# A change to a kernel

A Trainium2 kernel in Tile for eight cores. Each change is traced through the code before it is run; then its result is given, and at the end why.

## The inputs

From the reference program:

~~~python
D_MODEL = 1024
BATCH = 1
SEQ = 512
DEPTH = 2
N_META = 16
EXPAND = 2
D_INNER = EXPAND * D_MODEL
N_A = DEPTH // 2
N_B = DEPTH - N_A
GLA_HEADS = 4
GLA_DK_TOTAL = D_INNER // 2
GLA_HEAD_K = GLA_DK_TOTAL // GLA_HEADS
GLA_HEAD_V = D_INNER // GLA_HEADS
GLA_GATE_RANK = 16
GLA_GATE_NORMALIZER = 16.0
GLA_CHUNK = 16
GLA_IN_COLS = 2 * GLA_DK_TOTAL + D_INNER + GLA_GATE_RANK + D_INNER
FOX_HEADS = 16
FOX_HEAD_DIM = D_INNER // FOX_HEADS
FOX_BLOCK = 128
FOX_IN_COLS = 2 * D_INNER
KV_COLS = 2 * D_INNER + FOX_HEADS
RMS_EPS = 1e-6
NEG_INF = -1e30
kernel_name = "gla_fox_yoco_meta_hybrid"
_drawn_inputs = setup_float32
def setup_float32(seed: int = 0) -> dict:
    key = jax.random.key(0)
    ks = jax.random.split(key, 16)
    f32 = jnp.float32
    nrm = lambda k, shape, scale: jax.random.normal(k, shape, f32) * scale
    return {
        "x": nrm(ks[0], (BATCH, SEQ, D_MODEL), 1.0),
        "meta_tokens": nrm(ks[1], (N_META, D_MODEL), 1.0),
        "norm_g": 1.0 + nrm(ks[2], (DEPTH, D_MODEL), 0.02),
        "gla_w_in": nrm(ks[3], (N_A, D_MODEL, GLA_IN_COLS), D_MODEL ** -0.5),
        "gla_w_gate_up": nrm(ks[4], (N_A, GLA_GATE_RANK, GLA_DK_TOTAL), GLA_GATE_RANK ** -0.5),
        "gla_b_gate": nrm(ks[5], (N_A, GLA_DK_TOTAL), 0.02),
        "gla_head_norm_g": 1.0 + nrm(ks[6], (N_A, GLA_HEAD_V), 0.02),
        "gla_w_out": nrm(ks[7], (N_A, D_INNER, D_MODEL), 0.5 * D_INNER ** -0.5),
        "kv_norm_g": 1.0 + nrm(ks[8], (D_MODEL,), 0.02),
        "fox_w_kv": nrm(ks[9], (D_MODEL, KV_COLS), D_MODEL ** -0.5),
        "fox_b_forget": nrm(ks[10], (FOX_HEADS,), 0.02),
        "fox_w_in": nrm(ks[11], (N_B, D_MODEL, FOX_IN_COLS), D_MODEL ** -0.5),
        "fox_w_out": nrm(ks[12], (N_B, D_INNER, D_MODEL), 0.5 * D_INNER ** -0.5),
        "final_norm_g": 1.0 + nrm(ks[13], (D_MODEL,), 0.02),
    }
def setup_float32(seed=0):
    import zlib
    import numpy as np
    out = dict(_drawn_inputs(seed))
    spreads = {}
    factors = {'norm_g': 4.274,
     'gla_b_gate': 8.0,
     'gla_head_norm_g': 8.0,
     'kv_norm_g': 8.0,
     'fox_b_forget': 8.0,
     'final_norm_g': 2.746}
    for name, (base, spread) in spreads.items():
        noise = np.random.default_rng([zlib.crc32(name.encode()), seed]).standard_normal(out[name].shape)
        drawn = base * np.exp(spread * noise) if base else spread * noise
        out[name] = __import__('jax').numpy.asarray(drawn.astype(out[name].dtype))
    for name, factor in factors.items():
        out[name] = (out[name] * factor).astype(out[name].dtype)
    return out
def setup_inputs():
    return {k: jnp.asarray(v).astype(jnp.bfloat16) for k, v in setup_float32(0).items()}
~~~

## The kernel

This version passes the check below. Parts that the changes do not touch are left out, as marked.

~~~python
from contextlib import ExitStack
import numpy as np
import ml_dtypes
import concourse.bass as bass
import concourse.tile as tile
from concourse import mybir
ACT = mybir.ActivationFunctionType
ALU = mybir.AluOpType
BF = mybir.dt.bfloat16
F16 = mybir.dt.float16
F32 = mybir.dt.float32
U16 = mybir.dt.uint16
L = 528
HALF = 264
N = 88
M = 11
EPS = 1e-6
ALL8 = ("core_a", "core_b", "hbm")
HEAD4 = ("core_a", "core_b")
def input_shard_spec():
    return {
        "gla_w_gate_up": (None, None, HEAD4),
        "gla_b_gate": (None, HEAD4),
        "gla_w_out": (None, HEAD4, None),
        "fox_b_forget": (ALL8,),
        "fox_w_out": (None, ALL8, None),
    }
QI, QD, QL32, QL64 = 0, N, 2 * N, 2 * N + 32
KD, KL64, KL32 = 2 * N + 56, 3 * N + 56, 3 * N + 120
ETOT = 3 * N + 152
# ... lines 31 to 47 left out
def _pack(parts, dt):
    off, cols, o = {}, [], 0
    for k, v in parts.items():
        off[k] = (o, v.shape[1])
        o += v.shape[1]
        cols.append(v)
    return off, np.concatenate(cols, 1).astype(dt)
def _consts16():
    te, trem = _tables()
    a = np.arange(N)
    tri = (np.arange(128)[:, None] <= a[None, :]).astype(np.float64)
    return _pack({"te": te, "trem": trem, "id": np.eye(128), "tri": tri}, np.float16)
def _constsbf():
    neg = np.where(np.arange(N)[None, :] > np.arange(128)[:, None], 1e30, 0.0)
    return np.concatenate([np.eye(128), neg], 1).astype(ml_dtypes.bfloat16)
def _half_table():
    t = np.zeros((2, 128, N + 1))
    a = np.arange(N)
    t[1, a, a] = 1.0
    t[0, a[16:], a[16:]] = 1.0
    t[0, N + np.arange(16), np.arange(16)] = 1.0
    t[1, :, N] = 1.0
    return t.reshape(256, N + 1).astype(np.float16)
def _own_table():
    t = np.zeros((8, 128, 2 * M))
    m = np.arange(M)
    for c in range(8):
        t[c, c * M + m, m] = 1.0
        t[c, N + m, M + m] = 1.0
    return t.reshape(1024, 2 * M).astype(ml_dtypes.bfloat16)
def _sel_table():
    t = np.zeros((128, 2 * N))
    p = np.arange(N)
    t[8 + p % 8, p] = 1.0
    t[p[:, None], N + p[None, :]] = p[:, None] // 8 == p[None, :] // 8
    return t.astype(ml_dtypes.bfloat16)
class Plan:
    HOP = 0.17
    def __init__(self, arrivals, resources, fill):
        self.fill = fill
        self.window = 0.25
        self.lean = {"ACT": 0.0, "DVE": 0.0, "POOL": 0.0}
        self.free = {}
        self.time = dict(arrivals)
        self.res = {k: [0.0] * n for k, n in resources.items()}
        self.chains = []
    def add(self, gen, prio, after=0.0):
        self.chains.append([list(prio), gen, after, None, next(gen), (after, None)])
    def start(self, chain):
        engs, durs, deps, acq, rel, sig = chain[4]
        low = 0.0
        base, on = chain[5] if "^" in deps else chain[2:4]
        for d in deps:
            if d == "^":
                continue
            if d.lstrip("?") not in self.time:
                return None
            if d[0] == "?":
                continue
            low = max(low, self.time[d] + self.HOP)
        need = {}
        for a in acq:
            need[a] = need.get(a, 0) + 1
        for a, n in need.items():
            if len(self.res[a]) < n:
                return None
            low = max(low, sorted(self.res[a])[n - 1] + self.HOP)
        best = None
        for eng, dur in zip(engs, durs):
            t = base + (self.HOP if on not in (None, eng) else 0.03 if eng == "PE" else 0.12)
            t = max(t, self.free.get(eng, 0.0), low)
            cost = t + dur + (self.lean[eng] if len(engs) > 1 else 0.0)
            if best is None or cost < best[0]:
                best = (cost, t, eng, dur)
        return best[1:]
    def run(self):
        while self.chains:
            cand = [(self.start(c), i) for i, c in enumerate(self.chains)]
            cand = [(x, i) for x, i in cand if x is not None]
            assert cand, [c[4] for c in self.chains]
            first = min(x[0] for x, i in cand)
            (t, eng, dur), i = min(((x, i) for x, i in cand if x[0] <= first + self.window),
                                   key=lambda x: (self.chains[x[1]][0][0], x[0][0]))
            c = self.chains[i]
            engs, durs, deps, acq, rel, sig = c[4]
            if eng == "PE":
                self.fill(t - self.free.get(eng, 0.0))
            end = t + dur
            self.free[eng] = end
            for a in acq:
                self.res[a].sort()
                self.res[a].pop(0)
            for a in rel:
                a, _, lag = a.partition("@")
                self.res[a].append(end + float(lag or 0))
            for a in sig:
                a, _, lag = a.partition("@")
                self.time[a] = end + float(lag or 0)
            if "^" not in deps:
                c[5] = (c[2], c[3])
            if "^" not in deps or end >= c[2]:
                c[2], c[3] = end, eng
            if len(c[0]) > 1:
                c[0].pop(0)
            try:
                c[4] = c[1].send(eng)
            except StopIteration:
                self.chains.pop(i)
def step(eng, dur, deps="", acq="", rel="", sig=""):
    durs = dur if isinstance(dur, tuple) else (dur,)
    return eng.split("/"), durs, deps.split(), acq.split(), rel.split(), sig.split()
ORDER = []
AFTER = []
SLACK = (0.25, 0.0)
def pe(cols):
    return cols / 1950.0
def kernel(tc, ins, outs):
    nc = tc.nc
    out = outs[0]
    V, S, T, G = nc.vector, nc.scalar, nc.tensor, nc.gpsimd
    S.preload_act_table_set("natural_log_exp_and_others")
    o16, c16 = _consts16()
    d16 = nc.inline_tensor(c16, name="c16")
    dbf = nc.inline_tensor(_constsbf(), name="cbf")
    dhalf = nc.inline_tensor(_half_table(), name="chalf")
    dsel = nc.inline_tensor(_sel_table(), name="csel")
    down = nc.inline_tensor(_own_table(), name="cown")
    with ExitStack() as ctx:
        P = ctx.enter_context(tc.sbuf_pool(name="persist", bufs=1))
        W = ctx.enter_context(tc.sbuf_pool(name="work", bufs=2))
        PS = ctx.enter_context(tc.psum_pool(name="ps", bufs=1))
        def bank(shape, dt=F32):
            return PS.tile(shape, dt, tag="mm", name="mm", bufs=7)
        cid = nc.sync.partition_id()
        head = cid // 2
        half = cid % 2
        xin = ins["x"]
        def q_sync(dst, src):
            nc.sync.dma_start(out=dst, in_=src)
        def wload(dst, src):
            nc.sync.dma_start(out=dst, in_=src.rearrange("(k p) c -> p k c", p=128))
        xt = [P.tile([N + 16, 1024], BF, name="x0"), P.tile([N, 1024], BF, name="x1"), P.tile([N, 1024], BF, name="x2")]
        S.dma_start(out=xt[0][N:N + 16, :], in_=ins["meta_tokens"][:, :])
        q_sync(xt[0][16:N, :], xin[0, bass.ds(half * 264, 72), :])
        q_sync(xt[0][0:16, :], xin[0, bass.ds(half * 248, 16), :])
        gw = ins["gla_w_in"]
        wk = P.tile([128, 8, 256], BF, name="wk", tag="wk")
        wq = P.tile([128, 8, 256], BF, name="wq", tag="wq")
        wv = P.tile([128, 8, 512], BF, name="wv", tag="wv")
        wr = P.tile([128, 8, 512], BF, name="wr", tag="wr")
        wg = P.tile([128, 8, 16], BF, name="wg")
        rows1 = P.tile([16, 128], BF, name="rows1")
        rows = P.tile([20, 128], BF, name="rows")
        kbf = P.tile([128, 128 + N], BF, name="kbf")
        hsel = P.tile([128, N + 1], F16, name="hsel")
        k16 = P.tile([128, c16.shape[1]], F16, name="k16")
        wup = P.tile([17, 256], BF, name="wup")
        S.dma_start(out=rows1[:], in_=ins["norm_g"][:, :].flatten().rearrange("(k p) -> k p", p=128))
        S.dma_start(out=wup[0:16, :], in_=ins["gla_w_gate_up"][0, :, :])
        S.dma_start(out=wg[:], in_=gw[0, :, 4096:4112].rearrange("(k p) c -> p k c", p=128))
        G.dma_start(out=kbf[:], in_=dbf[:, :])
        G.dma_start(out=wup[16:17, :], in_=ins["gla_b_gate"][:, :])
        q_sync(hsel[:], dhalf[bass.ds(half * 128, 128), :])
        q_sync(xt[1][:], xin[0, bass.ds(half * 264 + 72, N), :])
        wload(wk[:], gw[0, :, bass.ds(head * 256 + 1024, 256)])
        q_sync(xt[2][:], xin[0, bass.ds(half * 264 + 160, N), :])
        wload(wv[:, :, 0:256], gw[0, :, bass.ds(head * 512 + 2048, 256)])
        q_sync(k16[:], d16[:, :])
        wload(wv[:, :, 256:512], gw[0, :, bass.ds(head * 512 + 2304, 256)])
        G.dma_start(out=rows[0:8, :], in_=ins["kv_norm_g"][:].rearrange("(k p) -> k p", p=128))
        G.dma_start(out=rows[8:16, :], in_=ins["final_norm_g"][:].rearrange("(k p) -> k p", p=128))
        G.dma_start(out=rows[16:20, :], in_=ins["gla_head_norm_g"][:, :].flatten().rearrange("(k p) -> k p", p=128))
        wload(wq[:], gw[0, :, bass.ds(head * 256, 256)])
        wload(wr[:, 0:4], gw[0, 0:512, bass.ds(head * 512 + 4112, 512)])
        wload(wr[:, 4:8], gw[0, 512:1024, bass.ds(head * 512 + 4112, 512)])
        voff = cid * 256
        kvw, fw = ins["fox_w_kv"], ins["fox_w_in"]
        w2 = dict((nm, P.tile([128, 8, 256], BF, name="w2" + nm)) for nm in "kq")
        wload(w2["k"][:], kvw[:, bass.ds(voff, 256)])
        wload(w2["q"][:], fw[0, :, bass.ds(voff, 256)])
        w2["v"] = P.tile([128, 8, 258], BF, name="w2v")
        bf_row = P.tile([1, 2], BF, name="bf_row")
        q_sync(bf_row[:], ins["fox_b_forget"][:].rearrange("(o c) -> o c", o=1))
        wo1 = P.tile([128, 4, 1024], BF, name="wo1")
        nc.sync.dma_start(out=wo1[:], in_=ins["gla_w_out"][0, :, :].rearrange("(k p) c -> p k c", p=128))
        wload(w2["v"][:, :, 0:256], kvw[:, bass.ds(voff + 2048, 256)])
        with nc.allow_non_contiguous_dma(reason="two forget columns"):
            wload(w2["v"][:, :, 256:258], kvw[:, bass.ds(cid * 2 + 4096, 2)])
        xo = []
        osel = P.tile([128, 2 * M], BF, name="osel")
        ksel = P.tile([N, 2 * N], BF, name="ksel")
        wo2 = []
        def late_loads():
            yield step("SP", 2.4, "rs21", sig="xo@2.0 ksel@2.2")
            for j in range(2):
                xo.append(P.tile([N + M, 1024], BF, name="xo%d" % j, tag="xo%d" % j))
            xo.append(P.tile([N + M, 1024], BF, name="xo2"))
# ... lines 245 to 253 left out
            w = w2["r"] = P.tile([128, 8, 256], BF, name="w2r")
            wload(w[:], fw[0, :, bass.ds(voff + 2048, 256)])
            yield step("SP", 1.6, "rb00 rb01 rb10 rb11 rb20 rb21", sig="wo2@2.0")
            w = P.tile([128, 2, 1024], BF, name="wo2", tag="wo2")
            wo2.append(w)
            nc.sync.dma_start(out=w[:], in_=ins["fox_w_out"][0, :, :].rearrange("(k p) c -> p k c", p=128))
        def c16v(name, n=None, m=None):
            o, w = o16[name]
            return k16[0:(n or 128), o:o + (m or w)]
        id16 = c16v("id")
        idb = kbf[:, 0:128]
        negm = kbf[:, 128:128 + N]
        ones_bf = P.tile([128, 128], BF, name="ones_bf")
        V.memset(ones_bf[:], 1.0)
        warm = P.tile([128, 256], BF, name="warm")
        V.memset(warm[:], 1.0)
        ones_row = P.tile([1, 128], BF, name="ones_row")
        V.memset(ones_row[:], 1.0)
        epsc = P.tile([128, 1], F32, name="epsc")
        V.memset(epsc[:], EPS)
        epsy = P.tile([128, 1], F32, name="epsy")
        V.memset(epsy[:], EPS / 4096.0)
        wps = PS.tile([128, 512], F32, name="wps")
        def fill(gap):
            cols = int((gap - 0.1) * 1500)
            while cols >= 128:
                c = min(cols, 256)
                T.matmul(wps[:, 0:c], ones_bf[:], warm[:, 0:c], start=True, stop=True)
                cols -= c
        fill(1.3)
        gains = P.tile([128, 36], F32, name="gains")
# ... lines 285 to 287 left out
        ghead = P.tile([128, 4], F32, name="ghead")
        sflag = P.tile([128, 1], F32, name="sflag")
        V.tensor_copy(sflag[:], hsel[:, N:N + 1])
        ktl = []
        gtl = []
        for b in range(3):
            t = P.tile([128, 2, 5, N], BF, name="ktd%d" % b)
            G.memset(t[:], 0.0)
            ktl.append(t)
            t = P.tile([128, N], F16, name="gtx%d" % b)
            V.memset(t[:], 1.0)
            gtl.append(t)
        KT = P.tile([128, 2, L], F16, name="KT")
        QT = P.tile([128, 2, L], F16, name="QT")
        SR = P.tile([128, 2, L], F16, name="SR")
        xv = P.tile([128, 5, 8, N], F16, name="xv", tag="wv")
        XV = [xv[:, t] for t in range(5)] + [P.tile([128, 8, N], F16, name="xv5", tag="xw0")[:]]
        V2 = [P.tile([N, 256], F16, name="V2_%d" % t) for t in range(6)]
        FL = [P.tile([N, 2, 2], F16, name="FL%d" % t) for t in range(6)]
        CB = P.tile([128, 2, L], F32, name="CB", tag="wq")
        h1 = [P.tile([128, 2 * M, 8], F16, name="h1_%d" % j) for j in range(3)]
        rs1 = [P.tile([128, 8, 64], F16, name="rs1_%d" % i) for i in range(2)]
        rs2 = [P.tile([128, 8, 64], F16, name="rs2_%d" % i) for i in range(2)]
        ra = [P.tile([128, 8, 8 * M], F16, name="ra%d" % j) for j in range(3)]
        rb = [P.tile([128, 2, 8, 8, M], F16, name="rb%d" % j) for j in range(3)]
        rc = [P.tile([128, 8, 8 * M], F16, name="rc%d" % t) for t in range(6)]
        rd = [P.tile([N, 8, 128], BF, name="rd%d" % t) for t in range(6)]
# ... lines 315 to 317 left out
        def send(dst, src, sem, **kw):
            n = cc.remote_dma_broadcast_einops(dst, src, remote_sem=cc.sems[sem], **kw)
            cc.wait_inc(cc.sems[sem], n, acquire=[dst])
        def evac(eng, dst, src, scale=None):
            if eng == "ACT":
                if scale is None:
                    S.copy(dst, src)
                else:
                    S.activation(dst, src, ACT.Copy, scale=scale)
            elif scale is None:
                V.tensor_copy(dst, src)
            else:
                V.tensor_scalar_mul(dst, src, scale)
        def on(e):
            return G if e == "POOL" else V
        def rstd_from(dst, src, n, inv, eps=None):
            S.activation(dst, src, ACT.Ln, bias=epsc[0:n, :] if eps is None else eps, scale=inv)
            S.activation(dst, dst, ACT.Exp, bias=0.0, scale=-0.5)
        def silu(dst, rp, shape, width, sig, gain=None):
            yield step("DVE", 0.07 + width * 1.04e-3, acq="sil", rel="ps")
            rcl = W.tile([128] + shape, F16, name="sil_r")
# ... lines 339 to 341 left out
            e = W.tile([128] + shape, F32, name="sil_e")
# ... lines 343 to 346 left out
            sg = W.tile([128] + shape, F16, name="sil_s")
# ... lines 348 to 356 left out
        B = [dict() for _ in range(3)]
        def more_gains():
            yield step("PE", 0.12, "rows", acq="ps")
            gps2 = bank([128, 20], BF)
            T.transpose(gps2[:], rows[:], idb[0:20, 0:20])
            yield step("DVE", 0.18, rel="ps", sig="gains")
            V.tensor_copy(gains[:, 16:36], gps2[:])
            V.tensor_scalar_mul(ghead[:], gains[:, 32:36], 1.0 / 64.0)
        bfb = P.tile([N, 2], F32, name="bfb")
        def bias():
            yield step("PE", 0.1, "bfr", acq="ps")
            bp = bank([N, 2])
            T.matmul(bp[:], ones_row[:, 0:N], bf_row[:], start=True, stop=True)
            yield step("DVE", 0.07, rel="ps", sig="bfb")
            V.tensor_copy(bfb[:], bp[:])
        pick = [("hsel", hsel[0:N + 16, 0:N]), ("kbf", idb[0:N, 0:N])]
        def prep0(b):
            d = B[b]
# ... lines 375 to 382 left out
            xw = d["xw"] = P.tile([128, 8, N], F16, name="xw%d" % b, tag="xw%d" % b)
            for a in range(2):
                e = yield step("ACT/DVE" if a else "DVE", (0.86, 0.43) if a else 0.43, "kbf" + " ^" * a, rel="ps", sig="xw%d" % b if a else "")
                g = gains[:, a * 4:a * 4 + 4]
                if e == "ACT":
# ... lines 388 to 391 left out
        def norm0(b):
            d = B[b]
            n = N if b else N + 16
            junk = W.tile([n, 1024], BF, name="junk", tag="z")
            rs = P.tile([n, 1], F32, name="xrs%d" % b)
            rq = P.tile([n, 1], F32, name="xrq%d" % b)
# ... lines 398 to 405 left out
            dg = P.tile([n, N], F16, name="dg%d" % b)
# ... lines 407 to 411 left out
            rn = d["rn"] = P.tile([128, N], F16, name="rn%d" % b)
            evac(e, rn[:], bp[:])
            e = yield step("DVE/POOL", (0.46, 1.5), "xw%d" % b, sig="xn%d" % b)
            d["xn"] = P.tile([128, 8, N], F16, name="xn%d" % b)
            on(e).tensor_mul(d["xn"][:], d["xw"][:], rn[:].unsqueeze(1).broadcast_to([128, 8, N]))
        def prep(b):
            d = B[b]
            rows_n = N
            junk = W.tile([N + 16, 1024], BF, name="junk", tag="z")
            rs = P.tile([N, 1], F32, name="xrs%d" % b)
            rq = P.tile([N, 1], F32, name="xrq%d" % b)
# ... lines 423 to 428 left out
            rstd_from(rs[0:rows_n, :], rs[0:rows_n, :], rows_n, 1.0 / 1024.0, rq[0:rows_n, :])
            yield step("DVE", 0.15, "kbf")
            dg = P.tile([N, N], F16, name="dg%d" % b)
            V.tensor_scalar_mul(dg[:], idb[0:N, 0:N], rs[:])
            xn = P.tile([128, 8, N], F16, name="xn%d" % b)
# ... lines 434 to 445 left out
        def gate(b):
            d = B[b]
            yield step("PE", 0.37, ("xn%d wg" if b > 1 else "xw%d wg") % b, acq="ps")
            xn = d["xn"] if b > 1 else d["xw"]
            gp = bank([16, N])
            for k in range(8):
                T.matmul(gp[:], wg[:, k, :], xn[:, k, :], start=k == 0, stop=k == 7)
            gt = gtl[b]
            if b > 1:
                e = yield step("ACT/DVE", (0.13, 0.16), rel="ps")
                evac(e, gt[0:16, :], gp[:])
            else:
                yield step("DVE", 0.16, "rn%d" % b, rel="ps")
                V.tensor_mul(gt[0:16, :], gp[:], d["rn"][0:16, :])
            yield step("PE", 0.14, "wup", acq="ps")
            lg = bank([N, 256])
            T.matmul(lg[:], gt[0:17, :], wup[:], start=True, stop=True)
            yield step("ACT", 0.27)
            ab = P.tile([N, 256], F32, name="ab%d" % b)
# ... lines 465 to 470 left out
            la = P.tile([N, 256], F16, name="la%d" % b)
            V.scalar_tensor_tensor(la[:], lg[:], 0.0, ab[:], op0=ALU.min, op1=ALU.subtract)
            d["la"] = la
        def kk(b):
            d = B[b]
            yield step("PE", pe(16 * N), ("xn%d wk" if b > 1 else "xw%d wk") % b, acq="ps")
            xn = d["xn"] if b > 1 else d["xw"]
            kp = bank([128, 2, N])
            for c in range(2):
                for k in range(8):
                    T.matmul(kp[:, c, :], wk[:, k, c * 128:(c + 1) * 128], xn[:, k, :], start=k == 0, stop=k == 7)
            e = yield step("ACT/DVE" if b > 1 else "DVE", (0.2, 0.25) if b > 1 else 0.25, "" if b > 1 else "rn%d" % b, rel="ps", sig="ks%d" % b)
            ks = P.tile([128, 2, N], F16, name="ks%d" % b)
# ... lines 484 to 488 left out
        def vv(b):
            d = B[b]
            yield step("PE", pe(16 * N), "xn%d wv0" % b, acq="ps")
            vp = bank([128, 4, N])
            for c in range(4):
                if c == 2:
                    yield step("PE", pe(16 * N), "wv1")
                for k in range(8):
                    T.matmul(vp[:, c, :], wv[:, k, c * 128:(c + 1) * 128], d["xn"][:, k, :], start=k == 0, stop=k == 7)
            e = yield step("ACT/DVE", (0.36, 0.44), rel="ps")
            vt = W.tile([128, 4, N], F16, name="vt", tag="u")
            evac(e, vt[:], vp[:], 1.0 / 16.0)
            yield step("PE", 0.28, "k16", acq="ps")
            vq = bank([N, 512], F16)
            for c in range(4):
                T.transpose(vq[:, c * 128:(c + 1) * 128], vt[:, c, :], id16)
            e = yield step("ACT/DVE", (0.48, 0.33), rel="ps", sig="vs%d" % b)
            vs = P.tile([N, 512], F16, name="vs%d" % b)
            evac(e, vs[:], vq[:])
            d["vs"] = vs
        def rem(b):
            d = B[b]
            yield step("PE", 0.3, "la%d ks%d k16" % (b, b), acq="ps ps ps")
            la, ks = d["la"], d["ks"]
            er = bank([N, 256])
# ... lines 514 to 519 left out
            for i in range(2):
                T.matmul(dps[:, i:i + 1], la[:, i * 128:(i + 1) * 128], k16[0:N, oe:oe + 1], start=True, stop=True)
            yield step("ACT", 0.27, acq="ers", rel="ps")
            ers = W.tile([N, 256], F32, name="ers")
            S.activation(ers[:], er[:], ACT.Exp)
            yield step("DVE", 0.34, rel="ps ers", sig="kr%d" % b)
            kr = P.tile([N, 256], F16, name="kr%d" % b)
# ... lines 527 to 529 left out
            dec = P.tile([128, 2], F32, name="dec%d" % b)
            S.activation(dec[:], dps[:], ACT.Exp)
            d["dec"] = dec
        def state(b):
# ... lines 534 to 540 left out
            st = P.tile([128, 2, 512], F16, name="st%d" % b)
# ... lines 542 to 550 left out
        def handoff(i):
            yield step("POOL", 0.1, "st2%d" % i, sig="rs1%d@0.85" % i)
            send(rs1[i][:], B[2]["st"][:, i, :].rearrange("p (r f) -> p r f", f=64), i, rearrange="R p S f -> S p R f")
            s2 = P.tile([128, 1024], F16, name="s2_%d" % i, tag="xo%d" % i)[:, 0:512].rearrange("p (h s f) -> p h s f", h=4, s=2)
            ev = rs1[i][:].rearrange("p (h s) f -> p h s f", s=2)[:, :, 0, :]
            for s in range(2):
                e = yield step("ACT/DVE", (0.32, 0.14), "rs1%d" % i + " ^" * s)
                evac(e, s2[:, :, s, :], ev)
            yield step("POOL", 0.1, sig="rs2%d@0.85" % i)
            send(rs2[i][:], s2.rearrange("p h s f -> p (h s) f"), 20 + i, rearrange="R p S f -> S p R f")
        def carry(b):
            yield step("DVE", 0.13, "dec%d" % (b - 1) + (" sc1" if b == 2 else ""), sig="sc%d" % b)
            sc = P.tile([128, 2], F32, name="sc%d" % b)
            if b == 1:
                V.tensor_scalar_mul(sc[:], B[0]["dec"][:], sflag[:])
            else:
                V.tensor_mul(sc[:], B[1]["sc"][:], B[1]["dec"][:])
            B[b]["sc"] = sc
        def qq(b):
            d = B[b]
            yield step("PE", pe(16 * N), "xn%d wq" % b, acq="ps")
            qp = bank([128, 2, N])
            for c in range(2):
                for k in range(8):
                    T.matmul(qp[:, c, :], wq[:, k, c * 128:(c + 1) * 128], d["xn"][:, k, :], start=k == 0, stop=k == 7)
            e = yield step("ACT/DVE", (0.2, 0.25), rel="ps", sig="q%d" % b)
            q = P.tile([128, 2, N], F16, name="qs%d" % b)
            evac(e, q[:], qp[:])
            d["q"] = q
        def ee(b):
            d = B[b]
            yield step("PE", pe(2 * ETOT), "la%d k16" % b, acq="ps ps")
            es = P.tile([128, 2, ETOT], F32, name="es%d" % b)
            d["es"] = es
            oe = o16["te"][0]
            eps_ = []
            for i in range(2):
                et = bank([128, ETOT])
                T.matmul(et[:], d["la"][:, i * 128:(i + 1) * 128], k16[0:N, oe:oe + ETOT], start=True, stop=True)
                eps_.append(et)
            for i in range(2):
                yield step("ACT", 0.42, "^" * i, rel="ps", sig="es%d" % b if i else "")
                S.activation(es[:, i, :], eps_[i][:], ACT.Exp)
        def lv(b):
            d = B[b]
            e = yield step("DVE/POOL", (0.6, 1.15), "q%d es%d ks%d" % (b, b, b), sig="lv%d" % b)
            q, ks, es, kt, E = d["q"], d["ks"], d["es"], ktl[b], on(e)
            d["ql32"] = P.tile([128, 2, 32], BF, name="ql32_%d" % b)
            d["ql64"] = P.tile([128, 2, 24], BF, name="ql64_%d" % b)
            E.tensor_mul(d["ql64"][:], q[:, :, 64:N], es[:, :, QL64:QL64 + 24])
            E.tensor_mul(d["ql32"][:], q[:, :, 32:64], es[:, :, QL32:QL32 + 32])
            E.tensor_mul(kt[:, :, 3, 0:64], ks[:, :, 0:64], es[:, :, KL64:KL64 + 64])
            E.tensor_mul(kt[:, :, 4, 0:32], ks[:, :, 0:32], es[:, :, KL32:KL32 + 32])
        def qix(b):
            d = B[b]
            e = yield step("DVE/POOL", (0.26, 0.45), "q%d es%d" % (b, b), sig="qi%d" % b)
            qi = P.tile([128, 2, N], F16, name="qi%d" % b)
            qx = P.tile([128, 2, N], F16, name="qx%d" % b)
            d["qi"], d["qx"] = qi, qx
            on(e).tensor_mul(qi[:], d["q"][:], d["es"][:, :, QI:QI + N])
            e = yield step("DVE/POOL", (0.26, 0.45), "sc%d" % b if b else "", sig="qx%d" % b)
            sc = d["sc"][:].unsqueeze(2).broadcast_to([128, 2, N]) if b else sflag[:].unsqueeze(1).broadcast_to([128, 2, N])
            on(e).tensor_mul(qx[:], qi[:], sc)
        def aa(b):
# ... lines 615 to 618 left out
            qd = P.tile([128, 2, N], BF, name="qd%d" % b)
# ... lines 620 to 637 left out
            at = P.tile([N, N], F16, name="at%d" % b)
            V.tensor_mul(at[:], ap[:], c16v("tri", N))
            d["at"] = at
        def rr(b):
            d = B[b]
            yield step("PE", pe(16 * N), "xn%d wr0 wr1 ?gains" % b, acq="ps")
            rp = bank([128, 4, N])
            for c in range(4):
                if c == 2:
                    yield step("PE", pe(16 * N))
                for k in range(8):
                    T.matmul(rp[:, c, :], wr[:, k, c * 128:(c + 1) * 128], d["xn"][:, k, :], start=k == 0, stop=k == 7)
            sr = P.tile([128, 4, N], F16, name="sr%d" % b)
            d["sr"] = sr
            yield from silu(sr[:], rp[:], [4, N], 4 * N, "sr%d" % b, ghead[:].unsqueeze(2).broadcast_to([128, 4, N]))
        def orms(b):
            d = B[b]
            yield step("ACT", 0.36, "u%d" % b, rel="ps", sig="sq%d" % b)
            sq = W.tile([128, 4, N], BF, name="sq")
# ... lines 657 to 662 left out
            rs = d["rs"] = P.tile([128, N], F32, name="ors%d" % b)
# ... lines 664 to 666 left out
        def oy(b):
# ... lines 668 to 680 left out
            u = W.tile([128, 4, N], F16, name="u", tag="u")
            V.tensor_mul(u[:], op[:], d["sr"][:])
            yield step("PE", pe(16 * N), "wo1", acq="ps ya")
            ys = []
            def ymm(hf):
                y = bank([128, 4, N])
                for k in range(4):
                    for c in range(4):
                        kc = (hf * 4 + k) * 128
                        T.matmul(y[:, k, :], wo1[:, c, kc:kc + 128], u[:, c, :], start=c == 0, stop=c == 3)
                ys.append(y)
            ymm(0)
            yield step("PE", pe(16 * N), acq="ps")
            ymm(1)
            ya = W.tile([128, N, 8], F16, name="ya", tag="ya", bufs=3)
# ... lines 696 to 700 left out
        def tok_major(y):
            return y[:].rearrange("p k n -> p n k")
        XR = {}
        XB = []
        def resid(j):
            yield step("PE", 0.2, "xo", acq="ps")
            xp = bank([128, 2 * M, 8])
            for k in range(8):
                T.matmul(xp[:, :, k], xo[j][:, k * 128:(k + 1) * 128], osel[0:N + M, :], start=True, stop=True)
            e = yield step("ACT/DVE", (0.2, 0.25), rel="ps", sig="xr%d" % j)
            XR[j] = P.tile([128, 2 * M, 8], BF, name="xr%d" % j)
            evac(e, XR[j][:], xp[:])
        def rms_steps(h, m, out):
            yield step("ACT", 0.2, rel="")
            sq = W.tile([128, 2 * M, 8], BF, name="hsq", bufs=4)
            S.activation(sq[:, 0:m, :], h, ACT.Square)
            yield step("PE", 0.2, acq="ps")
            sp = bank([128, m])
            for k in range(8):
                T.matmul(sp[:], ones_bf[:], sq[:, 0:m, k], start=k == 0, stop=k == 7)
            yield step("ACT", 0.42, rel="ps")
            rstd_from(out, sp[:], 128, 1.0 / 1024.0)
        def owner1(j):
# ... lines 724 to 730 left out
            r = P.tile([128, m], F32, name="hr%d" % j)
            yield from rms_steps(hp[:], m, r[:])
            yield step("DVE", 0.25)
            if not XB:
                XB.append(P.tile([128, 2048], F16, name="xb", tag="wo2"))
# ... lines 736 to 745 left out
        def fold(nm, g0):
            c = 258 if nm == "v" else 256
            for k in range(8):
                yield step("POOL", 0.57, "gains w2" + nm, sig="f" + nm if k == 7 else "")
                w = w2[nm]
                t = w2s[nm] = w[:].bitcast(F16)
                G.tensor_mul(t[:, k, :], w[:, k, :], gains[:, g0 + k:g0 + k + 1].broadcast_to([128, c]))
        def both(t, j):
            return t.rearrange("p c (h n) -> p c h n", h=2)[:, :, :, j * N:(j + 1) * N]
# ... lines 755 to 771 left out
        def relay(t):
            e = yield step("DVE/POOL", (0.25, 0.9), "rb%d%d" % (t % 3, t // 3), sig="xv%d" % t)
            on(e).tensor_copy(XV[t].rearrange("p k (r t) -> p k r t", t=M), rb[t % 3][:, t // 3].rearrange("p r k t -> p k r t"))
        def vproj(t):
# ... lines 776 to 781 left out
            f = P.tile([N, 2], F32, name="f%d" % t)
            ab = P.tile([N, 2], F32, name="fa%d" % t)
            V.tensor_add(f[:], vf[:, 256:258], bfb[:])
            yield step("DVE", 0.07, sig="f%d" % t)
            V.scalar_tensor_tensor(ab[:], f[:], -1.0, f[:], op0=ALU.mult, op1=ALU.min)
            yield step("ACT", 0.1)
            S.activation(ab[:], ab[:], ACT.Exp)
            yield step("ACT", 0.1)
            S.activation(ab[:], ab[:], ACT.Ln, bias=1.0)
            yield step("DVE", 0.07)
            V.scalar_tensor_tensor(f[:], f[:], 0.0, ab[:], op0=ALU.min, op1=ALU.subtract)
            yield step("DVE", 0.07)
            V.tensor_copy(FL[t][:, 0, :], f[:])
            yield step("DVE", 0.07, sig="FL%d" % t)
            V.tensor_sub(FL[t][:, 1, :], f[:], FL[t][:, 0, :])
        def vevac(t):
            e = yield step("ACT/DVE", (0.28, 0.34), "vp%d f%d" % (t, t), rel="ps", sig="V%d" % t)
            evac(e, V2[t][:], VP[t][:, 0:256])
        VP = {}
        def cum(t):
            t0 = t * N
            mk = t0 + N
            yield step("PE", 0.19, "FL%d" % t + (" CB%d" % (t - 1) if t else ""), acq="ps")
            cp = bank([128, 2, N])
            for h in range(2):
                for i in range(2):
                    T.matmul(cp[:, h, :], FL[t][:, i, h:h + 1].broadcast_to([N, 128]), c16v("tri", N), start=i == 0, stop=i == 1)
            e = yield step("ACT/DVE", (0.44, 0.32), rel="ps", sig="CB%d" % t)
            for h in range(2):
                if not t:
                    evac(e, CB[:, h, t0:mk], cp[:, h, :])
                elif e == "ACT":
                    S.activation(CB[:, h, t0:mk], cp[:, h, :], ACT.Identity, bias=CB[:, h, t0 - 1:t0])
                else:
                    V.tensor_scalar_add(CB[:, h, t0:mk], cp[:, h, :], CB[:, h, t0 - 1:t0])
        PP = {}
        SM, DN, PT = {}, {}, {}
        U2W = 12 * N
        WR = P.tile([128, U2W + 4 * 6 * N], F16, name="wr2", tag="wr")
        U = {}
        def scores(t, h):
            t0 = t * N
            mk = t0 + N
            segs = [(0, min(mk, 5 * N))] + ([(5 * N, mk)] if mk > 5 * N else [])
            need = " ".join("K%d" % j for j in range(min(t, 2) + 1)) + " Q%d" % (t % 3)
            yield step("PE", pe(mk + N), need + " ?CB%d" % t, acq=" ".join(["ps"] * len(segs)) + " p")
            sps = []
            for a, e in segs:
                sp = bank([N, e - a])
                has = e == mk
                T.matmul(sp[:], QT[:, h, t0:mk], KT[:, h, a:e], start=True, stop=not has)
                if has:
                    T.matmul(sp[:, t0 - a:e - a], idb[0:N, 0:N], negm[0:N, :], start=False, stop=True)
                sps.append(sp)
            yield step("DVE", 0.08 + 0.19 * (len(segs) - 1) + mk * 1.04e-3, "CB%d" % t, acq="z", rel=" ".join(["ps"] * len(segs)))
            z = W.tile([N, L], F32, name="z", tag="z")
            mx = W.tile([N, 2], F32, name="mx", bufs=4)
            last = len(segs) - 1
            for i, (a, e) in enumerate(segs):
                V.tensor_tensor_reduce(out=z[:, a:e], in0=sps[i][:], in1=CB[0:N, h, a:e], op0=ALU.add, op1=ALU.min, scale=1.0,
                                       scalar=mx[:, 0:1] if i else 3e38, accum_out=mx[:, i:i + 1])
            yield step("ACT", 0.3 + mk * 0.83e-3, rel="z", sig="e%d%d" % (t, h))
            p = W.tile([N, L], F16, name="p", bufs=4)
            if t not in SM:
                SM[t] = W.tile([N, 2], F32, name="sm")
            S.activation(p[:, 0:mk], z[:, 0:mk], ACT.Exp, bias=mx[:, last:last + 1], scale=-1.0, accum_out=SM[t][:, h:h + 1])
            PP[t, h] = p
        def norm(t):
            yield step("DVE", 0.07, "e%d0 e%d1" % (t, t))
            V.reciprocal(SM[t][:], SM[t][:])
            e = yield step("DVE/POOL", (0.26, 0.45), sig="n%d" % t)
            DN[t] = W.tile([N, 2, N], F16, name="dn")
            on(e).tensor_mul(DN[t][:], id16[0:N, 0:N].unsqueeze(1).broadcast_to([N, 2, N]), SM[t][:].unsqueeze(2).broadcast_to([N, 2, N]))
        def tr(t, h):
            mk = t * N + N
            nb = 1 + (t == 5)
            yield step("PE", pe(mk), "n%d" % t, acq="ps pts" + " ps" * (nb - 1), rel="p@0.2")
            p, dn = PP[t, h], DN[t]
            pts = PT[t, h] = WR[:, U2W + len(PT) % 4 * 6 * N:][0:N, 0:6 * N].rearrange("p (j n) -> p j n", n=N)
            groups = [list(range(t + 1))] if nb == 1 else [[0, 1, 2], [3, 4, 5]]
            pt = []
            for js in groups:
                b = bank([N, len(js), N])
                pt.append(b)
                for i, j in enumerate(js):
                    T.matmul(b[:, i, :], p[:, j * N:(j + 1) * N], dn[:, h, :], start=True, stop=True)
            for js, b in zip(groups, pt):
                n = len(js) * N
                e = yield step("ACT/DVE", (0.06 + n * 0.83e-3, 0.07 + n * 1.04e-3), "^" if js[0] else "", rel="ps", sig="pt%d%d" % (t, h) if js[-1] == t else "")
                evac(e, pts[:, js[0]:js[-1] + 1, :], b[:])
        def pv(t):
            t0 = t * N
            mk = t0 + N
            yield step("PE", pe(2 * mk), "pt%d0 pt%d1 " % (t, t) + " ".join("V%d" % i for i in range(t + 1)) + " ?SR%d" % (t % 3), acq="ps", rel="pts pts")
            op = bank([128, 2, N])
            for h in range(2):
                for j in range(t + 1):
                    T.matmul(op[:, h, :], V2[j][:, h * 128:(h + 1) * 128], PT[t, h][:, j, :], start=j == 0, stop=j == t)
            yield step("DVE", 0.26, "SR%d" % (t % 3), rel="ps", sig="uu%d" % t)
            U[t] = WR[:, t * 2 * N:(t + 1) * 2 * N].rearrange("p (h n) -> p h n", h=2)
            V.tensor_mul(U[t], op[:], SR[:, :, t0:mk])
        def y2(t):
            yield step("PE", pe(8 * N), "uu%d wo2" % t, acq="ps ya")
            yb = W.tile([128, N, 8], F16, name="yb", tag="ya", bufs=3)
            ys = []
            for hf in range(2):
                if hf:
                    yield step("PE", pe(8 * N), acq="ps")
                y = bank([128, 4, N])
                for k in range(4):
                    for i in range(2):
                        kc = (hf * 4 + k) * 128
                        T.matmul(y[:, k, :], wo2[0][:, i, kc:kc + 128], U[t][:, i], start=i == 0, stop=i == 1)
                ys.append(y)
            for hf in range(2):
                e = yield step("ACT/DVE", (0.36, 0.44), "^" * hf, rel="ps", sig="yb%d" % t if hf else "")
                evac(e, yb[:, :, hf * 4:hf * 4 + 4], tok_major(ys[hf]))
            yield step("POOL", 0.1)
            send(rc[t][:], yb[:].rearrange("p (s t) k -> p s (t k)", t=M), 8 + t, rearrange="R p S f -> S p R f")
            yield step("SP", 0.5, rel="ya@0.1", sig="rc%d@0.25" % t)
        GT, SUM = [], []
        def tail_consts():
            yield step("PE", 0.07, "ksel rows", acq="ps")
            g = bank([N, 128])
            T.matmul(g[:], ksel[0:20, 0:N], rows[:], start=True, stop=True)
            e = yield step("ACT/DVE", (0.17, 0.2), rel="ps")
            GT.append(P.tile([N, 128], F32, name="gt"))
            evac(e, GT[0][:], g[:])
            e = yield step("DVE/POOL", (0.15, 0.3), sig="gT")
            SUM.append(P.tile([N, N], F32, name="sum"))
            on(e).tensor_copy(SUM[0][:], ksel[0:N, N:2 * N])
        def owner2(t):
            j, h = t % 3, t // 3
            yield step("PE", pe(9 * 128), "rc%d h1%d" % (t, j), acq="ps")
            hp = bank([N, 128])
            T.matmul(hp[:], h1[j][:, h * M:(h + 1) * M, :].rearrange("p t k -> p (t k)"), id16, start=True, stop=False)
            for i in range(8):
                T.matmul(hp[:], rc[t][:, i, :], id16, start=False, stop=i == 7)
            yield step("ACT", 0.26)
            sq = W.tile([N, 128], BF, name="sq2")
            ss = W.tile([N, 1], F32, name="ss2", bufs=3)
            S.activation(sq[:], hp[:], ACT.Square, scale=1.0 / 32.0, accum_out=ss[:])
            yield step("PE", 0.08, "gT", acq="ps")
            sp = bank([N, 1])
            T.matmul(sp[:], SUM[0][:], ss[:], start=True, stop=True)
            yield step("ACT", 0.4, rel="ps")
            r = W.tile([N, 1], F32, name="r2", bufs=3)
            rstd_from(r[:], sp[:], N, 1.0)
            yield step("DVE", 0.27, rel="ps")
            xf = P.tile([N, 128], BF, name="xf%d" % t)
            V.scalar_tensor_tensor(xf[:], hp[:], r[:], GT[0][:], op0=ALU.mult, op1=ALU.mult)
            yield step("POOL", 0.1)
            send(rd[t][:], xf[:], 14 + t, repeat="R p f -> S p R f")
            yield step("SP", 0.5, sig="rd%d@1.15" % t)
        def final(t):
            yield step("SP", 1.0, "rd%d" % t)
            if t == 0:
                nc.sync.dma_start(out=out[0, 6:72, :].flatten().rearrange("(r q d) -> q r d", r=6, d=128), in_=rd[0][:, 2:8, :])
                nc.sync.dma_start(out=out[0, 0:6, :].flatten().rearrange("(q d) -> q d", d=128), in_=rd[0][40:N, 1, :])
            else:
                nc.sync.dma_start(out=out[0, t * N - 16:t * N + N - 16, :].flatten().rearrange("(r q d) -> q r d", r=8, d=128), in_=rd[t][:])
        plan = Plan(
            dict(x0=3.75, kbf=3.9, hsel=4.3, wg=4.2, x1=5.15, x2=7.65, wk=7.1, wup=7.1, wv0=9.25, k16=9.8, wv1=11.4, rows=5.5,
                 wq=13.0, wr0=14.6, wr1=16.2, w2k=17.75, w2q=19.35, bfr=19.6, wo1=22.75, w2v=24.7),
            dict(ps=7, ers=2, sil=2, ya=3, z=2, p=4, pts=4),
            fill)
        chains = []
        for b in range(3):
            chains += ([prep(b)] if b > 1 else [prep0(b), norm0(b)]) + [gate(b), kk(b), vv(b), rem(b), state(b)]
        chains += [handoff(0), handoff(1)]
        chains.append(more_gains())
        chains += [carry(1), carry(2)]
        for b in range(3):
            chains += [oy(b), orms(b), resid(b), owner1(b), qq(b), ee(b), lv(b), aa(b), qix(b), rr(b)]
        chains += [late_loads(), bias()]
        for nm, g0 in (("k", 16), ("q", 8), ("v", 16), ("r", 8)):
            chains.append(fold(nm, g0))
        chains.append(tail_consts())
        for t in range(8):
            if t < 3:
                chains += [proj("k", t), proj("q", t)]
            if t < 6:
                chains += [relay(t), vproj(t), vevac(t), cum(t), scores(t, 0), scores(t, 1)]
            if t and t < 4:
                chains += [proj("r", t - 1)]
            if t and t < 7:
                chains += [norm(t - 1), tr(t - 1, 0), tr(t - 1, 1), pv(t - 1), y2(t - 1)]
            if t > 1:
                i = t - 2
                chains += [owner2(i), final(i)]
        for i, c in enumerate(chains):
            plan.add(c, ORDER[i] if ORDER else [i], AFTER[i] if AFTER else 0.0)
        plan.window, plan.lean["ACT"] = SLACK
        plan.free["PE"] = 3.5
        with tc.manual_schedule():
            plan.run()
        print("PLAN", {k: round(v, 1) for k, v in plan.time.items()})
~~~

## The check

Each version is built for the chip and then run in the instruction-level simulator with its race detector on. The run must end, and the outputs must be finite and agree with the reference within bounds. A version can fail by a data race, a semaphore race, a deadlock, NaN or inf, wrong values, a read of memory that it has not written, or a refusal by the build. The simulator fills memory that was never written with NaN and refuses most reads of bytes that still belong to an earlier tile. Tile gives a tile its slot at its first write; tiles of one tag take their slots in the order in which the code first writes them, while other ready work may be reordered; a deadlock over slots is found when the kernel is built.

## Change 1, to the kernel above

~~~diff
--- before.py
+++ after.py
@@ -156,9 +156,170 @@
 def step(eng, dur, deps="", acq="", rel="", sig=""):
     durs = dur if isinstance(dur, tuple) else (dur,)
     return eng.split("/"), durs, deps.split(), acq.split(), rel.split(), sig.split()
-ORDER = []
-AFTER = []
-SLACK = (0.25, 0.0)
+ORDER = [
+    [-68.32, 92.34, 255.57],
+    [740.63, 662.19, 628.4, 641.05, 811.17, 864.78, 1202.79],
+    [-396.99, -459.91, -678.34, -397.94, -773.76, -561.26, -843.76],
+    [220.84, -278.76],
+    [297.53, 204.68, 187.72, 409.68, 322.57],
+    [-491.21, -375.4, -33.36, -700.61],
+    [111.36, 42.1, -113.57],
+    [-522.43, -128.43, -255.66],
+    [699.97, 749.6, 627.31, 570.79, 426.06, 280.39, 619.09],
+    [-208.86, 155.0, -79.43, -121.91, 75.41, 163.87, 320.61],
+    [271.19, 489.47],
+    [212.15, 200.8, 470.14, 295.28, 323.89],
+    [81.68, 124.29, 15.76, 170.06],
+    [-162.58, -105.48, -280.18],
+    [670.62, 563.11, 298.56, 542.35, 607.41, 356.83, 680.22],
+    [-260.28, -323.32, -177.04, -205.29, 103.78, -287.95, -111.4],
+    [-86.02, 139.0],
+    [480.38, 540.21, 261.83, 311.95, 374.51],
+    [-503.56, -287.42, -258.36, -339.28],
+    [262.86, 72.43, 32.5],
+    [-140.87, -338.18, -488.33, -621.15],
+    [114.51, 530.18, 535.05, 26.67],
+    [110.8, -307.87],
+    [298.37],
+    [-1013.4],
+    [185.36, 364.16, -116.55, 28.45, 284.59, 395.84, 477.63],
+    [484.82, 714.7, 323.07, 803.95],
+    [158.85, -215.26],
+    [16.12, -280.17, -120.39, -157.63, -194.08, -306.76, 111.77, -107.57],
+    [-101.89, -20.55],
+    [-532.64, -499.79, -599.46],
+    [-139.25],
+    [-265.09, -390.48, -554.96],
+    [-96.22, -504.25],
+    [-412.1, -386.96, -293.05, -248.76, -146.18, -264.41, -221.66, -429.73],
+    [140.92, 94.24, 298.38, -99.34, 175.61, -79.92, -107.48],
+    [343.0, 167.54, 290.35, 596.67],
+    [576.79, 244.71],
+    [-400.69, -577.48, -524.86, -271.44, -350.03, -449.27, -248.11, -584.78],
+    [-317.78, -226.9],
+    [-588.7, -381.35, -648.72],
+    [-20.46],
+    [-409.54, -196.58, -39.86],
+    [189.21, -252.82],
+    [625.26, 484.5, 380.11, 480.77, 474.92, 55.78, 359.08, 344.46],
+    [139.82, 55.87, 161.09, 167.07, 132.77, 219.69, 126.02],
+    [-198.16, -31.15, -215.53, -197.9],
+    [521.57, 300.53],
+    [-104.78, -229.41, -368.11, -349.82, -397.77, -431.18, -302.45, -347.84],
+    [302.12, 312.22],
+    [383.78, 176.54, 344.56],
+    [83.5],
+    [-14.71, 60.38, 86.36],
+    [-338.67, -169.87],
+    [101.76, -50.69, 67.1, 152.87, 379.12, 173.5, 276.57, 407.54],
+    [143.01, 153.62, 670.33],
+    [348.28, 378.69],
+    [-65.36, 55.32, -209.22, -362.69, -411.27, -727.1, -508.77, -539.78],
+    [358.0, 425.05, 299.74, 315.91, 182.2, 127.64, 238.71, 147.67],
+    [705.63, 88.47, 286.35, 529.86, 419.88, 468.53, 542.4, 386.76],
+    [240.4, 162.53, 327.46, 84.82, 197.76, 251.45, 376.86, 385.24],
+    [-282.8, -584.87, -434.86],
+    [-171.94, -1.63, -96.66],
+    [92.03, 46.24, 698.62],
+    [398.27],
+    [506.15, 387.3, 348.45, 254.27, 304.39, 379.36, 306.42, 761.69],
+    [-519.83],
+    [478.01, 581.61],
+    [99.14, -147.93, 162.47],
+    [621.12, 613.73, 120.86],
+    [593.25, -10.29, 145.37],
+    [122.28, 136.15, 86.7],
+    [-40.06],
+    [639.27, 542.88, 926.37, 630.54, 599.93, 726.33, 680.58, 775.14],
+    [-283.26],
+    [774.27, 679.49],
+    [261.27, 295.66, 133.13],
+    [668.58, 205.04, 102.8],
+    [173.43, 92.03, 83.59, 393.29, 284.28, -26.19, 495.23],
+    [972.94, 729.37],
+    [259.4, 549.81],
+    [-214.74, -157.61],
+    [-228.87, -193.56],
+    [215.67, 80.38, 344.77, -25.62, 327.47, 320.36],
+    [-367.78, 83.31, -201.99],
+    [105.1, -81.29, -229.24],
+    [115.6],
+    [588.21, 487.05, 144.27, 378.41, 101.56, 349.96, 503.35, 347.62],
+    [-47.91],
+    [138.9, -278.14],
+    [-78.75, -347.35, -210.67],
+    [-278.97, -736.04, -585.0],
+    [523.39, 533.98, 451.49, 559.03, 603.99, 704.03, 384.13],
+    [512.67, 645.3],
+    [448.24, 180.19],
+    [-653.61, 177.42],
+    [-208.27, 208.12],
+    [-54.75, -564.23, 24.44, -38.98, 24.44, -549.04],
+    [-191.74, -214.14, -319.29, -355.54, -377.51, -380.93, -456.44],
+    [164.22],
+    [543.85],
+    [-13.83, -124.02, -23.83, -144.41, -62.83, -138.52, -111.59, -319.45],
+    [-169.12],
+    [-314.35, -411.2],
+    [-384.97, -247.52, -390.38],
+    [352.26, 580.24, 748.34],
+    [182.92, 4.8, -287.4, -17.94, 241.62, -121.58, 113.5],
+    [151.34, -17.01],
+    [583.1, 527.71],
+    [545.41, 619.33],
+    [-1115.45, -837.17],
+    [-119.0, 136.68, 389.85, -64.85, 377.99, 431.22],
+    [404.77, 586.07, 455.82, 527.11, 442.85, 601.46, 729.51],
+    [28.27],
+    [126.47],
+    [944.94, 832.56, 896.09, 665.73, 683.46, 857.6, 296.55, 501.49],
+    [288.04],
+    [811.81, 987.09],
+    [183.05, 254.98, -155.61],
+    [-306.71, -253.42, -133.06],
+    [196.04, 797.96],
+    [840.92, 1392.54],
+    [862.2, 964.44],
+    [-97.94, 402.08],
+    [-185.6, -20.22, -120.04, 192.23, -106.36, -213.38],
+    [-185.82, 160.15, -55.53, -289.96, -73.47, -300.92, -301.02],
+    [-201.41],
+    [-211.12],
+    [-172.44, 143.21, 184.96, 224.22, 396.22, 407.56, 424.96, 508.16],
+    [-690.29],
+    [46.44, -105.16],
+    [-987.87, -478.88, -765.79],
+    [-317.91, -389.98, -247.17],
+    [437.98, 330.93],
+    [-100.18, -646.57],
+    [228.15, 266.45],
+    [637.21, 1071.81],
+    [399.11, 186.91, 224.72, 303.83, 64.76, -49.71],
+    [277.18, 360.95, 562.2, 366.61, 507.55, 437.12, 403.66],
+    [-569.21],
+    [-211.74, 222.3],
+    [152.55, -447.65, -517.71],
+    [588.43, 620.82, 881.17],
+    [89.14, 549.9],
+    [-44.87, -17.6, -106.6, -94.2, -229.94, -442.81],
+    [642.16, 595.78, 379.72, 666.56, 358.42, 569.48, 517.13],
+    [-36.23],
+    [181.63, 249.0, 56.69, 83.67, 8.35, 45.34, 273.48],
+    [406.38],
+]
+AFTER = [
+    0.00, 0.00, 0.00, 0.00, 0.00, 0.00, 18.42, 0.00, 0.00, 0.00, 0.00, 0.00, 0.00, 0.00, 7.49, 0.00,
+    0.00, 0.00, 0.00, 0.00, 0.00, 0.00, 6.51, 0.00, 0.00, 0.00, 0.00, 0.00, 0.00, 0.00, 0.00, 0.00,
+    22.36, 0.00, 19.78, 0.00, 31.29, 0.00, 0.00, 23.75, 0.00, 0.00, 0.00, 0.00, 20.95, 33.26, 0.00,
+    0.00, 0.00, 23.00, 26.47, 31.48, 27.69, 31.97, 25.26, 0.00, 26.60, 0.00, 40.45, 0.00, 0.00,
+    35.08, 0.00, 0.00, 0.00, 0.00, 41.12, 0.00, 0.00, 0.00, 43.85, 58.00, 40.22, 42.34, 0.00, 45.51,
+    0.00, 0.00, 55.50, 0.00, 0.00, 0.00, 0.00, 62.94, 48.02, 48.00, 0.00, 0.00, 53.36, 0.00, 0.00,
+    0.00, 52.39, 0.00, 0.00, 68.32, 0.00, 0.00, 65.81, 72.97, 0.00, 39.05, 0.00, 0.00, 51.78, 0.00,
+    57.36, 0.00, 0.00, 0.00, 0.00, 63.85, 0.00, 0.00, 0.00, 0.00, 43.85, 0.00, 0.00, 0.00, 54.11,
+    0.00, 0.00, 0.00, 0.00, 0.00, 0.00, 0.00, 52.14, 0.00, 0.00, 0.00, 0.00, 0.00, 65.26, 0.00,
+    0.00, 0.00, 63.86, 0.00, 0.00, 0.00, 0.00, 0.00, 67.97, 0.00, 0.00, 0.00, 0.00,
+]
+SLACK = (0.02, 0.0)
 def pe(cols):
     return cols / 1950.0
 def kernel(tc, ins, outs):
@@ -843,14 +1004,14 @@
             yield step("ACT", 0.3 + mk * 0.83e-3, rel="z", sig="e%d%d" % (t, h))
             p = W.tile([N, L], F16, name="p", bufs=4)
             if t not in SM:
-                SM[t] = W.tile([N, 2], F32, name="sm")
+                SM[t] = W.tile([N, 2], F32, name="sm", bufs=6)
             S.activation(p[:, 0:mk], z[:, 0:mk], ACT.Exp, bias=mx[:, last:last + 1], scale=-1.0, accum_out=SM[t][:, h:h + 1])
             PP[t, h] = p
         def norm(t):
             yield step("DVE", 0.07, "e%d0 e%d1" % (t, t))
             V.reciprocal(SM[t][:], SM[t][:])
             e = yield step("DVE/POOL", (0.26, 0.45), sig="n%d" % t)
-            DN[t] = W.tile([N, 2, N], F16, name="dn")
+            DN[t] = W.tile([N, 2, N], F16, name="dn", bufs=6)
             on(e).tensor_mul(DN[t][:], id16[0:N, 0:N].unsqueeze(1).broadcast_to([N, 2, N]), SM[t][:].unsqueeze(2).broadcast_to([N, 2, N]))
         def tr(t, h):
             mk = t * N + N
@@ -919,13 +1080,13 @@
                 T.matmul(hp[:], rc[t][:, i, :], id16, start=False, stop=i == 7)
             yield step("ACT", 0.26)
             sq = W.tile([N, 128], BF, name="sq2")
-            ss = W.tile([N, 1], F32, name="ss2", bufs=3)
+            ss = W.tile([N, 1], F32, name="ss2", bufs=6)
             S.activation(sq[:], hp[:], ACT.Square, scale=1.0 / 32.0, accum_out=ss[:])
             yield step("PE", 0.08, "gT", acq="ps")
             sp = bank([N, 1])
             T.matmul(sp[:], SUM[0][:], ss[:], start=True, stop=True)
             yield step("ACT", 0.4, rel="ps")
-            r = W.tile([N, 1], F32, name="r2", bufs=3)
+            r = W.tile([N, 1], F32, name="r2", bufs=6)
             rstd_from(r[:], sp[:], N, 1.0)
             yield step("DVE", 0.27, rel="ps")
             xf = P.tile([N, 128], BF, name="xf%d" % t)
@@ -941,8 +1102,8 @@
             else:
                 nc.sync.dma_start(out=out[0, t * N - 16:t * N + N - 16, :].flatten().rearrange("(r q d) -> q r d", r=8, d=128), in_=rd[t][:])
         plan = Plan(
-            dict(x0=3.75, kbf=3.9, hsel=4.3, wg=4.2, x1=5.15, x2=7.65, wk=7.1, wup=7.1, wv0=9.25, k16=9.8, wv1=11.4, rows=5.5,
-                 wq=13.0, wr0=14.6, wr1=16.2, w2k=17.75, w2q=19.35, bfr=19.6, wo1=22.75, w2v=24.7),
+            dict(x0=4.2, kbf=3.9, hsel=4.35, wg=4.15, x1=5.15, x2=7.45, wk=6.9, wup=5.2, wv0=9.0, k16=9.6, wv1=11.2, rows=6.9,
+                 wq=12.8, wr0=14.4, wr1=16.0, w2k=17.6, w2q=19.2, bfr=19.4, wo1=22.5, w2v=24.5),
             dict(ps=7, ers=2, sil=2, ya=3, z=2, p=4, pts=4),
             fill)
         chains = []
@@ -975,4 +1136,3 @@
         plan.free["PE"] = 3.5
         with tc.manual_schedule():
             plan.run()
-        print("PLAN", {k: round(v, 1) for k, v in plan.time.items()})
~~~

### Trace

1. Diff hunks, in order.
   - `ORDER` and `AFTER` go from empty to tables of lists and floats; `SLACK` goes from `(0.25, 0.0)` to `(0.02, 0.0)`. They touch the emission order of all chains, hence every shared tag.
   - `sm` and `dn` (pool W, SBUF) go from the pool's 2 slots to 6.
   - `ss2` and `r2` (W) go from 3 to 6.
   - Arrival times in `Plan(...)` are altered, with the same keys.
   - The `PLAN` print is removed.

2. Do the tables fit the chains? With two chains for `prep0`, `norm0` at b=0,1 and one `prep` at b=2, the first loop gives 7+7+6 = 20. Two handoffs, `more_gains` and two carries give 25. Thirty from the second b loop give 55; `late_loads`, `bias` 57; four folds 61; `tail_consts` 62. The t loop adds 8, 14, 16, 14, 13, 13, 7, 2, so 149. `AFTER` has rows of 16, 16, 15, 14, 15, 15, 15, 15, 15, 13, which is 149. In `ORDER`, index 20 has 4 entries for `handoff(0)`, which has 4 steps; index 98 has 7 for `owner2(0)`, which has 7; index 99 and the final index have 1 for `final`. `if len(c[0]) > 1: c[0].pop(0)` also tolerates a short list. Lengths agree, and no IndexError follows.

3. Can a new order emit a read before its write? `start` returns None while `d.lstrip("?") not in self.time`, and `self.time` gains a signal only in the iteration that sends the chain into the writing code. So a signal dependency, soft ones included, still forces program order whatever the priority. For example, `qix(1)` waits on `sc1` before reading `d["sc"]`, and `norm(t)` waits on `e%d0 e%d1`. `rr` reads `ghead` behind `?gains`. Arrival numbers only start the model's clock: the loads are emitted before `plan.run()`, and Tile makes the semaphores of a tracked DMA. An earlier `wup=5.2` cannot expose stale bytes.

4. Rotating tags guarded by counters. `mm` has 7 slots and `ps=7`; `ya` has 3 and `ya=3`; `z` and `p` are acquired by `scores`. `mx` has 4 slots, but one lives between the `z` acquire and the exp that releases `z`, so at most two are live. The `p` release sits on the `tr` step that reads it. A tight window does not change these counts.

5. Tags without counters. `sm`, `dn`, `ss2`, `r2` serve t=0..5 only, so six slots mean no tile ever waits for an earlier one; reordered t values cannot deadlock there. `hsq` has 4 slots for 3 users. `sq2` is written and never read, so nothing holds it past its write.

6. Could tag `u` (2 slots, `vt` of three `vv` plus `u` of three `oy`) lock? The bad case is `vt2` written before the transposes of either `vt0` or `vt1` are emitted. The transpose priority of `vv(0)` is 409.68 and of `vv(1)` 295.28, while `vv(2)`'s matmul steps carry 480.38 and 540.21. The lower value wins when both are ready at one time, and k16 (9.6) precedes wv1 (11.2), so `vt0`'s transposes are ready soon after its evacuation. They go out before `vv(2)`'s second half. For `oy`, index 45 (`oy(2)`) starts no earlier than 33.26, while `oy(0)` has no such floor. No cycle shows there.

7. Shared physical slots: `WR` tag `wr`, `CB` tag `wq`, `xv` tag `wv`. `WR` is first written by a `tr` evacuation or `uu`. `rr` indices 34, 44, 54 carry floors of 19.78, 20.95 and 25.26. Scores need `K0` and `Q0`, made from the exchanged blocks, far later (relay and proj floors are about 40). The readers of `wr` go out first.

8. The hand-made ring in `WR`: `len(PT) % 4` picks the slot in emission order, while `pts` only counts four. Can a `tr` take a slot whose `pv` is not yet emitted, when `pv` runs out of order? Floors: `proj("q",1)` 58.00, `tr(4,0)` 65.26, `tr(1,1)` 68.32; `proj("q",2)` 48.00; `scores(3,0)` 51.78. So t=1 and t=4 come last. If t=0,2,3,5 all go first, they take numbers 0 to 7, in whole pairs. The remaining four take numbers 8 to 11: slots 0, 1, 2, 3, all distinct, so `pv(1)` coming last reads its own data.

9. The dangerous variant of that: `tr(1,0)` emitted before `tr(5,·)`. Then it is number 6, slot 2; t=5 takes 7 and 8, `tr(4,1)` 9 and `tr(4,0)` 10, which is slot 2 again while `pv(1)` waits for `tr(1,1)` at 68.32. `pv(1)` would read another block's weights. Which holds? Q1 appears after 58.00; scores, exp and `norm(1)` follow, so `tr(1,0)` is ready about 60 to 61. `vproj(5)` has a floor of 52.14, and its 8 short steps plus `cum(5)` and scores put `tr(5,·)` around 58 to 60. The order favours the safe case but the margin is small; `vproj` and `proj` are partly left out, so exact times cannot be formed.

10. Within the first eight, is a swap harmful? Four slots hold two full pairs. If a later pair's `pv` precedes the earlier one's, the next `tr` would overwrite the earlier pair. `y2(0)` and `y2(2)` have floors of 62.94 and 63.85, but those bind `y2`, not `pv`: `pv(0)` and `pv(2)` have 0.00, and `pv(2)`'s priority is -1115.45. They need V0..Vt and SR. `pv(0)` does wait softly on `SR0` (floor of `proj("r",0)` 55.50) and `pv(2)` on `SR2` (57.36), close together; t=3 shares SR0. A swap is possible, not shown.

11. Space: `dn` is 2·88·2 = 352 bytes, so four more slots are 1408 bytes; `sm`, `ss2`, `r2` add small tiles. The total cannot be formed from the printed lines, and growth is small. No operand changes memory.

12. Collectives: all cores build the same program, so the reordered `send` calls are in one order everywhere. Each keeps its own semaphore index and destination, for example `8 + t` with `rc[t]` and `14 + t` with `rd[t]`, so no two of these `send` calls share a semaphore.

13. Weighing: dependencies, counted resources and the enlarged tags survive reordering. The riskiest new access is the `tr` evacuation into `WR` slot `len(PT) % 4`; the line that limits it is `acq="ps pts"` with the release in `pv`, which is exact only while pairs retire in ring order. The floors make t=1 and t=4 the last users, with distinct slots. The forecast is a pass, with wrong values through that ring as the main alternative and a tag deadlock next.

Verdict before the run: it passes the check (chance of passing: 69 in 100).

### Result

The version passed the check.

## Why change 1 passed

A near version deadlocked:

~~~text
concourse.bass_interp.DeadlockException: Deadlock detected!
Tile sm_1836 (needed by I-1837, InstActivation from kernel.py::1008) is waiting for a slot of tag 'sm' (without tag= or offset=, a tile's tag is its name) of pool 'work' (bufs=2); all of that tag's slots are held by sm_1796, sm_1804.
If the tiles on a line above must be live at the same time, raise bufs= for their tag or give some of them another tag.
Core 0, ins I-1845, InstActivation from kernel.py::1008 deadlocked waiting for instruction I-1837, InstActivation from kernel.py::1008 to start in instruction I-1845
[cut]
~~~

From that version to this one:

~~~diff
--- before.py
+++ after.py
@@ -1005,5 +1005,5 @@
             p = W.tile([N, L], F16, name="p", bufs=4)
             if t not in SM:
-                SM[t] = W.tile([N, 2], F32, name="sm")
+                SM[t] = W.tile([N, 2], F32, name="sm", bufs=6)
             S.activation(p[:, 0:mk], z[:, 0:mk], ACT.Exp, bias=mx[:, last:last + 1], scale=-1.0, accum_out=SM[t][:, h:h + 1])
             PP[t, h] = p
@@ -1012,5 +1012,5 @@
             V.reciprocal(SM[t][:], SM[t][:])
             e = yield step("DVE/POOL", (0.26, 0.45), sig="n%d" % t)
-            DN[t] = W.tile([N, 2, N], F16, name="dn")
+            DN[t] = W.tile([N, 2, N], F16, name="dn", bufs=6)
             on(e).tensor_mul(DN[t][:], id16[0:N, 0:N].unsqueeze(1).broadcast_to([N, 2, N]), SM[t][:].unsqueeze(2).broadcast_to([N, 2, N]))
         def tr(t, h):
@@ -1081,5 +1081,5 @@
             yield step("ACT", 0.26)
             sq = W.tile([N, 128], BF, name="sq2")
-            ss = W.tile([N, 1], F32, name="ss2", bufs=3)
+            ss = W.tile([N, 1], F32, name="ss2", bufs=6)
             S.activation(sq[:], hp[:], ACT.Square, scale=1.0 / 32.0, accum_out=ss[:])
             yield step("PE", 0.08, "gT", acq="ps")
@@ -1087,5 +1087,5 @@
             T.matmul(sp[:], SUM[0][:], ss[:], start=True, stop=True)
             yield step("ACT", 0.4, rel="ps")
-            r = W.tile([N, 1], F32, name="r2", bufs=3)
+            r = W.tile([N, 1], F32, name="r2", bufs=6)
             rstd_from(r[:], sp[:], N, 1.0)
             yield step("DVE", 0.27, rel="ps")
~~~

The place that could break most easily is a `W` tag whose tiles are counted by no resource of `Plan`, because the new `ORDER`, `AFTER` and `SLACK` decide how many tiles of it are open at once.

`scores` opens `SM[t]` at the first head of a block. The tile stays in use until `norm(t)` has run its reciprocal and the `tensor_mul` into `DN[t]`. No name in `acq` holds this to two: `z` counts another tile, and `p`, taken for each head and given back in `tr` after `norm`, stops only at four, so `p=4` lets single heads of three or four blocks be open together. `SM[t] = W.tile([N, 2], F32, name="sm", bufs=6)` keeps it right. The blocks are t = 0 to 5, so there are six tiles, six slots, and no tile waits.

In the near version the tag had the pool's two slots. Its message names `sm_1836`, needed by I-1837, the exp of `scores`, waiting while `sm_1796` and `sm_1804` hold both. Likely the instructions that would free those two stand behind I-1837 in a fixed engine order, such as the other heads' exps on ScalarE; the message is cut before the cycle closes.

The rule, slots against tiles open in emission order, comes from the code and the message. `dn`, `ss2` and `r2` got six slots as well; no run shows each one's need.

On a chip. No chip run of this version is shown, and a pass in the simulator leaves that open.

The trace in hindsight. Step 5 decided it: six slots for six blocks, so no `sm` tile waits.

One ground in step 7 is false: it puts the relay and proj floors behind `K0` and `Q0` at about 40, but in `AFTER` the rows of `proj("k", 0)`, `proj("q", 0)` and `relay(0)`, indices 62 to 64, are 0.00, and 40.22 belongs to `relay(1)`. The pass agrees with that step's conclusion, not with this ground. 

Step 9's doubt over the `WR` ring rested on guessed times with `vproj` and `proj` partly left out, as did step 10's swap; step 6 used planned priorities in place of a full replay. The pass settles that none of these produced wrong values or a deadlock in this order. It does not show which block came last. Step 11 left the space total unformed; the build accepted it.

To carry over. When a change reorders the emission of chains in a manual schedule, list each rotating tag that no counted resource guards and compare its `bufs` with the tiles that can be open at once in the new order.
